# Moving the low-part subtraction of the mixer's weight pairs from GpSimd to the Vector engine

A Trainium2 kernel in raw Bass, reviewed for correctness before it was run.

## The reference

~~~python
import jax, jax.numpy as jnp
from jax import lax
import numpy as np
D_MODEL = 1024
BATCH = 1
SEQ = 512
DEPTH = 1
HEAD_DIM = 64
N_Q_HEADS = D_MODEL // HEAD_DIM
N_KV_HEADS = N_Q_HEADS // 4
D_CONV = D_MODEL
CONV_WIDTH = 3
WINDOW = 128
BLOCK = 128
D_FF = ((8 * D_MODEL // 3 + 127) // 128) * 128
EPS = 1e-6
SPLITS = [D_CONV, D_CONV, D_CONV,
          N_Q_HEADS * HEAD_DIM, N_KV_HEADS * HEAD_DIM, N_KV_HEADS * HEAD_DIM,
          D_MODEL, D_MODEL]
D_IN = sum(SPLITS)
kernel_name = "hybrid_gated_conv_swa_encoder_block"
def rms_norm(x, gain):
    xf = x.astype(jnp.float32)
    y = xf * lax.rsqrt(jnp.mean(xf * xf, axis=-1, keepdims=True) + EPS)
    return (y * gain.astype(jnp.float32)).astype(x.dtype)
def dwconv3(x, w):
    ch = x.shape[-1]
    pad = (CONV_WIDTH - 1) // 2
    return lax.conv_general_dilated(
        x, w.astype(x.dtype)[:, None, :], window_strides=(1,),
        padding=((pad, pad),), dimension_numbers=("NWC", "WIO", "NWC"),
        feature_group_count=ch)
def alibi_slopes(n_heads):
    return jnp.asarray(2.0 ** (-8.0 * np.arange(1, n_heads + 1) / n_heads), dtype=jnp.float32)
def windowed_gqa(q, k, v, sink):
    b, s, _, hd = q.shape
    g = N_Q_HEADS // N_KV_HEADS
    nb = s // BLOCK
    qb = q.reshape(b, nb, BLOCK, N_KV_HEADS, g, hd)
    def band(t):
        tp = jnp.pad(t, ((0, 0), (BLOCK, BLOCK), (0, 0), (0, 0)))
        tp = tp.reshape(b, nb + 2, BLOCK, N_KV_HEADS, hd)
        return jnp.concatenate([tp[:, :-2], tp[:, 1:-1], tp[:, 2:]], axis=2)
    kb, vb = band(k), band(v)
    scores = jnp.einsum('bnqkgd,bnjkd->bkgnqj', qb, kb).astype(jnp.float32)
    scores = scores * (1.0 / np.sqrt(hd)).astype(np.float32)
    blk = jnp.arange(nb)[:, None]
    qpos = blk * BLOCK + jnp.arange(BLOCK)[None, :]
    kpos = (blk - 1) * BLOCK + jnp.arange(3 * BLOCK)[None, :]
    dist = jnp.abs(qpos[:, :, None] - kpos[:, None, :])
    valid = (dist <= WINDOW) & (kpos[:, None, :] >= 0) & (kpos[:, None, :] < s)
    slopes = alibi_slopes(N_Q_HEADS).reshape(N_KV_HEADS, g, 1, 1, 1)
    bias = -slopes * dist.astype(jnp.float32)[None, None]
    scores = jnp.where(valid[None, None], scores + bias[None], -1e30)
    sink_b = sink.astype(jnp.float32).reshape(1, N_KV_HEADS, g, 1, 1, 1)
    m = jnp.maximum(jnp.max(scores, axis=-1, keepdims=True), sink_b)
    p = jnp.exp(scores - m)
    p = p / (jnp.sum(p, axis=-1, keepdims=True) + jnp.exp(sink_b - m))
    out = jnp.einsum('bkgnqj,bnjkd->bnqkgd', p.astype(v.dtype), vb)
    return out.reshape(b, s, N_Q_HEADS * hd)
def token_mixer(h, w_in, conv_w, q_gain, k_gain, sink, w_o):
    b, s, _ = h.shape
    proj = h @ w_in
    cb, cc, cu, q, k, v, ga, gb = jnp.split(proj, np.cumsum(SPLITS)[:-1].tolist(), axis=-1)
    y_a = cb * dwconv3(cc * cu, conv_w)
    q = rms_norm(q.reshape(b, s, N_Q_HEADS, HEAD_DIM), q_gain)
    k = rms_norm(k.reshape(b, s, N_KV_HEADS, HEAD_DIM), k_gain)
    v = v.reshape(b, s, N_KV_HEADS, HEAD_DIM)
    y_b = windowed_gqa(q, k, v, sink)
    merged = jax.nn.sigmoid(ga) * y_a + jax.nn.sigmoid(gb) * y_b
    return merged @ w_o
def conv_ffn(h, w_up, ffn_conv_w, ffn_conv_b, w_down):
    a, gbr = jnp.split(h @ w_up, 2, axis=-1)
    a = dwconv3(a, ffn_conv_w) + ffn_conv_b
    return (jax.nn.gelu(a) * gbr) @ w_down
def setup_inputs(seed: int = 0) -> dict:
    key = jax.random.key(seed)
    ks = jax.random.split(key, 16)
    nrm = jax.random.normal
    f32 = jnp.float32
    L, D = DEPTH, D_MODEL
    return {
        "x": nrm(ks[0], (BATCH, SEQ, D), f32),
        "c": nrm(ks[1], (BATCH, D), f32),
        "w_ada": nrm(ks[2], (L, D, 6 * D), f32) * (0.5 * D ** -0.5),
        "b_ada": nrm(ks[3], (L, 6 * D), f32) * 0.01,
        "norm1_gain": 1.0 + 0.02 * nrm(ks[4], (L, D), f32),
        "w_in": nrm(ks[5], (L, D, D_IN), f32) * D ** -0.5,
        "conv_w": nrm(ks[6], (L, CONV_WIDTH, D_CONV), f32) * CONV_WIDTH ** -0.5,
        "q_gain": 1.0 + 0.02 * nrm(ks[7], (L, HEAD_DIM), f32),
        "k_gain": 1.0 + 0.02 * nrm(ks[8], (L, HEAD_DIM), f32),
        "sink": 0.5 * nrm(ks[9], (L, N_Q_HEADS), f32),
        "w_o": nrm(ks[10], (L, D, D), f32) * D ** -0.5,
        "norm2_gain": 1.0 + 0.02 * nrm(ks[11], (L, D), f32),
        "w_up": nrm(ks[12], (L, D, 2 * D_FF), f32) * D ** -0.5,
        "ffn_conv_w": nrm(ks[13], (L, CONV_WIDTH, D_FF), f32) * CONV_WIDTH ** -0.5,
        "ffn_conv_b": 0.01 * nrm(ks[14], (L, D_FF), f32),
        "w_down": nrm(ks[15], (L, D_FF, D), f32) * D_FF ** -0.5,
    }
def reference(x, c, w_ada, b_ada, norm1_gain, w_in, conv_w, q_gain, k_gain, sink,
              w_o, norm2_gain, w_up, ffn_conv_w, ffn_conv_b, w_down):
    c_act = jax.nn.silu(c)
    for l in range(DEPTH):
        mod = c_act @ w_ada[l] + b_ada[l]
        sh1, sc1, g1, sh2, sc2, g2 = [t[:, None, :] for t in jnp.split(mod, 6, axis=-1)]
        h = rms_norm(x, norm1_gain[l]) * (1.0 + sc1) + sh1
        x = x + g1 * token_mixer(h, w_in[l], conv_w[l], q_gain[l], k_gain[l], sink[l], w_o[l])
        h = rms_norm(x, norm2_gain[l]) * (1.0 + sc2) + sh2
        x = x + g2 * conv_ffn(h, w_up[l], ffn_conv_w[l], ffn_conv_b[l], w_down[l])
    return x
_drawn_inputs = setup_inputs
def setup_inputs(seed=0):
    import zlib
    import numpy as np
    out = dict(_drawn_inputs(seed))
    spreads = {}
    factors = {'b_ada': 4.606,
     'norm1_gain': 7.692,
     'q_gain': 200.0,
     'k_gain': 200.0,
     'sink': 8.0,
     'norm2_gain': 64.0,
     'ffn_conv_b': 200.0}
    for name, (base, spread) in spreads.items():
        noise = np.random.default_rng([zlib.crc32(name.encode()), seed]).standard_normal(out[name].shape)
        drawn = base * np.exp(spread * noise) if base else spread * noise
        out[name] = __import__('jax').numpy.asarray(drawn.astype(out[name].dtype))
    for name, factor in factors.items():
        out[name] = (out[name] * factor).astype(out[name].dtype)
    return out
~~~

## The kernel before

This version passed the check below.

Parts that the change does not touch are left out, as marked.

~~~python
import concourse.bass as bass
from concourse import mybir
from contextlib import ExitStack
import numpy as np
class Tally:
    def __init__(self, eng, sem):
        self.eng, self.sem, self.n, self.turn = eng, sem, 0, 0
    def enter(self, i, per):
        self.start, self.per, self.turn = self.n, per, i * per
    def leave(self, turns):
        assert self.n - self.start == self.per, (self.n - self.start, self.per)
        self.n, self.turn = self.start + turns * self.per, 0
    def inc(self, ins):
        ins.then_inc(self.sem, 1)
        self.n += 1
    def link(self, ins):
        self.inc(ins)
        self.eng.wait_ge(self.sem, self.turn + self.n)
def encoder_block(nc, x, c, w_ada, b_ada, norm1_gain, w_in, conv_w, q_gain, k_gain, sink, w_o,
                  norm2_gain, w_up, ffn_conv_w, ffn_conv_b, w_down, out):
    fp32, f32r = mybir.dt.float32, mybir.dt.float32r
    ALU, ACT, AX = mybir.AluOpType, mybir.ActivationFunctionType, mybir.AxisListType
    MUL, ADD, SUB, MAX = ALU.mult, ALU.add, ALU.subtract, ALU.max
    P = 128
    S, D = x.shape[1], x.shape[2]
    KT = D // P
    NB = S // P
    HD = q_gain.shape[1]
    H = D // HD
    KV = H // 4
    HG = H // KV
    FF = w_down.shape[1]
    FT = FF // P
    PC = 2 * P
    EPS = 1e-6
    BAND = 3 * P
    MASKED = -1e35
    GELU_C, GELU_S = 0.044715, float(np.sqrt(2 / np.pi))
    RS = 1.0 / np.sqrt(HD)
    COL_B, COL_C, COL_U, COL_Q = 0, D, 2 * D, 3 * D
    COL_K = 4 * D
    COL_V = COL_K + KV * HD
    COL_GA = COL_V + KV * HD
    COL_GB = COL_GA + D
    NM = 6
    P_MIX = 0
    P_WO = P_MIX + NM * KV
    P_UP = P_WO + D // PC
    P_DOWN = P_UP + 2 * (FF // PC)
    CH = [8, 8, FT - 16]
    P_END = P_DOWN + len(CH) * (D // PC)
    PA_C, PA_B, PA_G1, PA_G2, PA_CW = 0, KT, 7 * KT, 8 * KT, 9 * KT
    PA_QG, PA_KG = 12 * KT, 12 * KT + 1
    ROWS1 = 12 * KT + 2
    PA_FW, PA_FB = ROWS1, ROWS1 + 3 * FT
    ROWS2 = 4 * FT
    HT = KT // 2
    RING = 8
# ... lines 59 to 63 left out
    with ctx:
        def sb(name, shape, dt=fp32, into=ctx):
            return into.enter_context(nc.sbuf_tensor(name, shape, dt))
        def sem(name):
            return ctx.enter_context(nc.semaphore(name))
# ... lines 69 to 118 left out
        bank = [ctx.enter_context(nc.psum_tensor(f"bank{i}", [P, S], fp32)) for i in range(8)]
        SC, TB, OB, MB = (2, 3), (4, 5), 6, 7
# ... lines 121 to 173 left out
        HS = S // 2
        WO_BANK = [2, 3, 0, 1, 4, 5]
        WO_HALVES = [(0, 6, 6), (0, 7, 7), (1, 6, 4), (1, 7, 5)]
# ... lines 177 to 182 left out
        def half(c):
            return slice(c * HS, (c + 1) * HS)
        def wo_parts(k):
            if k < HT:
                return k_st[:, 0, k, :], k_st[:, 1, k, :]
            return h_hi[:, k, :], h_lo[:, k, :]
        def by_pool(m):
            return m < KT and m % 2 == 1
        def h2_signal(m):
            if by_pool(m):
                return h2_ready_pool, m // 2 + 1
            return h2_ready, m // 2 + 1 if m < KT else m - HT + 1
        def tb(f):
            return (a_buf, b_buf)[f % 4 // 2][:, f % 2, :]
        def at(i, per, n):
            return n if i is None else i * per + n
        TS = [[0, 1], [2, 3, 4], [5, 6, 7], [8, 9]]
        NT = 10
        def kinds(g):
            return "CUBAQG" if g < KV - 1 else "CUBAG"
        def pair_of(g, i):
            return P_MIX + 1 + NM * g + i
        def slots(g):
            return 4 * len(kinds(g))
        SCORE = [(5, 9, 13, 16), (0, 5, 10, 15), (0, 5, 10, 15), (0, 4, 8, 12)]
        TURN = [(11, 15, 18, 21), (6, 11, 16, 21), (6, 11, 16, 21), (6, 10, 14, 17)]
        Q_TURN = (19, 21)
        Q0_TURN = (1, 2)
        K_TURN = {3: (0,), 4: (1, 2), 5: (3,)}
        ADA_TURN = (0, 2)
        GEMV_AT = {n + 1: n for n in range(KT)}
        def pv_slot(g, b):
            return TURN[g][b] + len(TS[b]) - 1
        def q_use(q, u):
            return (0, 2, 6, 10)[q] + u
# ... lines 218 to 223 left out
        STEPS_UP = 8
        block = ctx.enter_context(nc.Block())
        @block.sync
        def _(sp):
            def load(i, per, n, src):
                if n >= 2:
                    sp.wait_ge(lo_ready, at(i, 2 * per, 2 * n - 2))
                sp.dma_start(w_raw[:, n % 2, 0:src.shape[1], :], src).then_inc(w_in_slot[n % 2], 16)
            def parameters():
                rows = KT
# ... lines 234 to 248 left out
            def kvq(t):
                if t >= 4:
                    sp.wait_ge(kv_l, t - 3)
                rows = slice(t * P, (t + 1) * P)
                sp.dma_start(kv_raw[t % 4], w_in[0, rows, COL_K:COL_K + 2 * PC]).then_inc(kvq_in[t % 4], 16)
                sp.dma_start(w_raw[:, 0, t, :], w_in[0, rows, COL_Q:COL_Q + PC]).then_inc(kvq_in[t % 4], 16)
            def ada_tiles(i):
                by_tile = w_ada[0, :, 0:2 * D].rearrange("(k p) (s n) -> p k s n", p=P, s=2)
# ... lines 257 to 272 left out
            COL = {"C": COL_C, "U": COL_U, "B": COL_B, "A": COL_GA, "Q": COL_Q, "G": COL_GB}
# ... lines 274 to 286 left out
            for g in range(KV):
                for i, kind in enumerate(kinds(g)):
                    col = COL[kind] + (g + (kind == "Q")) * PC
                    load(None, 0, pair_of(g, i), wi[:, :, col:col + PC])
                    if i >= 3:
                        ada_load(g, 2 * i - 6)
                        ada_load(g, 2 * i - 5)
                    if i == 0 and g:
                        ada_load(g - 1, 6)
                        ada_load(g - 1, 7)
            for n in range(D // PC):
                load(None, 0, P_WO + n, wo[:, :, n * PC:(n + 1) * PC])
                if n < 2:
                    ada_load(KV - 1, 4 + 2 * n)
                    ada_load(KV - 1, 5 + 2 * n)
            with sp.Fori(1, FF // PC + 1) as j1:
                j = j1 - 1
                for n in range(2):
                    load(j, 2, P_UP + n, wu[:, :, bass.ds(j1 * PC + (n * FF - PC), PC)])
            with sp.Fori(1, 3) as i1:
                i = i1 - 1
                for n in range(6):
                    q, k0 = n // 3, 8 * (n % 3)
                    load(i, 6, P_DOWN + n, wd[:, k0:k0 + CH[n % 3], bass.ds(i1 * (2 * PC) + (q - 2) * PC, PC)])
        @block.gpsimd
        def _(pool):
            steps = Tally(pool, pool_done)
            def low(i, per, n, units=(0, 1)):
                for u in units:
                    pool.wait_ge(hi_ready, at(i, 2 * per, 2 * n + u + 1))
                    pool.tensor_tensor(w_lo[:, n % 2, u], w_raw[:, n % 2, :, u * P:(u + 1) * P],
                                       w_hi[:, n % 2, u], SUB).then_inc(lo_ready, 1)
            def low_by_halves(n, u):
                pool.wait_ge(hi_ready, 2 * n + u + 1)
                for k in (slice(0, HT), slice(HT, KT)):
                    ins = pool.tensor_tensor(w_lo[:, n % 2, u, k, :], w_raw[:, n % 2, k, u * P:(u + 1) * P],
                                             w_hi[:, n % 2, u, k, :], SUB)
                ins.then_inc(lo_ready, 1)
            steps.link(pool.memset(ident[:, :], 0.0))
            pool.affine_select(out=ident[:, :], in_=ident[:, :], compare_op=ALU.not_equal, fill=1.0, base=0,
                               pattern=[[-1, P]], channel_multiplier=1).then_inc(const_done, 1)
            pool.memset(ones[:, :], 1.0).then_inc(const_done, 1)
            pool.iota(ndist[:, :], pattern=[[-1, BAND]], base=P, channel_multiplier=1,
                      allow_small_or_imprecise_dtypes=True).then_inc(const_done, 1)
            pool.wait_ge(dist_done, 1)
            steps.link(pool.affine_select(out=ndist[:, :], in_=ndist[:, :], compare_op=ALU.is_ge, fill=MASKED,
                                          base=2 * P, pattern=[[-1, BAND]], channel_multiplier=1))
            steps.link(pool.affine_select(out=ndist[:, :], in_=ndist[:, :], compare_op=ALU.is_ge, fill=MASKED,
                                          base=0, pattern=[[1, BAND]], channel_multiplier=-1))
            def start_low(t):
                pool.wait_ge(kv_h, t + 1)
                pool.tensor_tensor(kv_lo[:, t, :], kv_raw[t % 4], kv_hi[:, t, :], SUB).then_inc(kv_l, 1)
                pool.wait_ge(*((q0_h, t + 1) if t < KT - 1 else (hi_ready, 2)))
                ins = pool.tensor_tensor(w_lo[:, 0, :, t, :], w_raw[:, 0, t, :].rearrange("p (u n) -> p u n", u=2),
                                         w_hi[:, 0, :, t, :], SUB)
                ins.then_inc(*((q0_l, 1) if t < KT - 1 else (lo_ready, 2)))
            pool.wait_ge(r_copy, 1)
            pool.wait_ge(xt_done, KT)
            for t in range(KT):
                pool.wait_ge(xt_out, t + 1)
                pool.tensor_tensor(hT[:, t, :], xT[:, t, :], a_buf[:, 0, :], MUL).then_inc(xr_pool, 1)
                start_low(t)
            low(None, 0, P_MIX + 1)
            pool.wait_ge(kv_done, NB)
            for h in range(HG):
                slope = float(np.float32(2.0 ** (-8.0 * (h + 1) / H)))
                pool.tensor_scalar(bias[:, h, :], ndist[:, :], slope, 1.0, MUL, MUL).then_inc(bias_done, 1)
            pool.wait_ge(kn_ready, 1)
            low(None, 0, P_MIX + 2)
            for g in range(KV):
                for i in range(2 * len(kinds(g))):
                    if pair_of(g, i // 2) + 2 <= P_WO:
                        low_by_halves(pair_of(g, i // 2) + 2, i % 2)
                    if i == 8 and g < KV - 1:
                        pool.wait_ge(score_free, (g + 1) * NB * HG + 2)
                        pool.tensor_scalar(bias[:, :, :], bias[:, :, :], 2.0 ** (-8 * HG // H), 1.0,
                                           MUL, MUL).then_inc(bias_done, 1)
            pool.wait_ge(s_done, KV * NB * HG)
            for k in range(KT - 2):
                hi, lo = wo_parts(k)
                if k < HT:
                    pool.wait_ge(mix_free, k + 3)
                    pool.tensor_scalar(hi, merged[:, k, :], 1.0, 1.0, MUL, MUL).then_inc(m_hi_pool, 1)
                    pool.wait_ge(m_hi_pool, k + 1)
                else:
                    pool.wait_ge(m_hi, k - HT + 1)
                pool.tensor_tensor(lo, merged[:, k, :], hi, SUB).then_inc(m_lo, 1)
            for n in range(P_WO + 1, P_UP + 1):
                low(None, 0, n)
            for f in range(1, KT, 2):
                pool.wait_ge(h2_f, f // 2 + 1)
                pool.tensor_tensor(h_lo[:, f, half(0)], tb(f)[:, half(0)], h_hi[:, f, half(0)],
                                   SUB).then_inc(h2_ready_pool, 1)
            low(None, 0, P_UP + 1)
            with pool.Fori(0, FF // PC) as j:
                for n in range(2):
                    low(j, 2, P_UP + n + 2)
            for n in range(P_DOWN + 2, P_END):
                low(None, 0, n)
        @block.scalar
        def _(act):
            steps = Tally(act, act_done)
            def high(i, per, n, units=(0, 1)):
                act.wait_ge(w_in_slot[n % 2], at(i, 16 * per // 2, in_slot(n)))
                if n >= 2:
                    act.wait_ge(units_done, at(i, 2 * per, 2 * n - 3 + units[-1]))
                for u in units:
                    act.activation(w_hi[:, n % 2, u], w_raw[:, n % 2, :, u * P:(u + 1) * P],
                                   ACT.Copy).then_inc(hi_ready, 1)
            act.wait_ge(c_t, 1)
            act.activation(c_act[:, 1, :], bank[5][:, 0:KT], ACT.Tanh, scale=0.5).then_inc(c_th, 1)
            def table_of_roots():
                act.activation(st[:, 5, 15:16], ones[:, 0:1], ACT.Sqrt)
            act.wait_ge(const_done, 2)
            table_of_roots()
            for b in range(NB):
                act.wait_ge(x_in[b], 16)
                act.activation(h_hi[:, 2 * b:2 * b + 2, :].rearrange("p k n -> p (k n)"), x_nat[:, b, :], ACT.Square,
# ... lines 405 to 412 left out
            def start_high(t):
                act.wait_ge(kvq_in[t % 4], 32 * (t // 4) + 32)
                act.activation(kv_hi[:, t, :], kv_raw[t % 4], ACT.Copy).then_inc(kv_h, 1)
                ins = act.activation(w_hi[:, 0, :, t, :], w_raw[:, 0, t, :].rearrange("p (u n) -> p u n", u=2), ACT.Copy)
                ins.then_inc(*((q0_h, 1) if t < KT - 1 else (hi_ready, 2)))
            def h_high(t):
                act.wait_ge(amp_done, t // 2 + 1)
                act.wait_ge(xr_pool, t + 1)
                act.activation(h_hi[:, t, :], hT[:, t, :], ACT.Identity, bias=mod[:, t:t + 1],
                               scale=amp[:, 0, t:t + 1]).then_inc(h_h, 1)
                if t:
                    act.wait_ge(h_ready, t)
                act.activation(bank[OB][:, :], hT[:, t, :], ACT.Identity, bias=mod[:, t:t + 1],
                               scale=amp[:, 0, t:t + 1]).then_inc(h_f, 1)
            def first_product(i):
# ... lines 428 to 460 left out
            def query(q, u):
                unit(pair_of(q - 1, 4) if q else 0, u)
                if q:
                    act.wait_ge(s_done, q * NB * HG)
                for o in range(2):
                    r = slice(o * HD, (o + 1) * HD)
                    act.activation(q_st[r, 2 * u + o, :], bank[u][r, :], ACT.Copy).then_inc(q_hi, 1)
                if q == 1:
# ... lines 469 to 479 left out
            for b in range(NB):
                act.wait_ge(kn_ready, b + 1)
                act.activation(v_st[:, b, :, 0, :], v_heads(b), ACT.Copy).then_inc(v_high, 1)
            root(None, 0, 2, NB * HG, 1, 2)
            def key_high(j):
                act.wait_ge(kt_done, j + 1)
                act.activation(k_st[:, 0, j, :], bank[OB + j % 2][:, :], ACT.Identity,
                               scale=c_act[:, 1, 0:1]).then_inc(kh_done, 1)
            for g in range(KV):
                def conv_c(u):
                    unit(pair_of(g, 0), u)
                    act.wait_ge(mix_free, g * 2 + 1 + u)
                    act.activation(a_buf[:, u, :], bank[u][:, :], ACT.Copy).then_inc(g_act, 1)
                def exps(b):
                    w = BAND if 0 < b < NB - 1 else 2 * P
                    act.wait_ge(shift_ready, g * NB + (b + 1))
                    for h in range(HG):
                        act.activation(prob[:, b % 2, h, 0:w], prob[:, b % 2, h, 0:w], ACT.Exp,
                                       bias=sm[:, 1, b, h:h + 1], accum_out=sm[:, 3, b, h:h + 1]).then_inc(exp_done, 1)
                    act.activation(sm[:, 4, b, :], sm[:, 2, b, :], ACT.Exp).then_inc(exp_done, 1)
                def normalise(b):
                    w = P * len(TS[b])
                    act.wait_ge(n_ready, g * NB + (b + 1))
                    for h in range(HG):
                        act.activation(prob[:, b % 2, h, 0:w], prob[:, b % 2, h, 0:w], ACT.Identity,
                                       scale=sm[:, 5, b, h:h + 1]).then_inc(p_ready, 1)
# ... lines 506 to 517 left out
                def gate(kind, u):
                    unit(pair_of(g, kinds(g).index(kind)), u)
                    if kind == "A":
                        act.wait_ge(mix_free, g * 2 + 1 + u)
# ... lines 522 to 524 left out
                for slot in range(slots(g) + 1):
# ... lines 526 to 533 left out
                    i, u = slot // 4 - 1 + (slot % 4) // 2, (slot // 2 + 1) % 2
                    kind = kinds(g)[i] if slot >= 2 and slot % 2 == 0 else None
                    if kind == "C":
                        conv_c(u)
# ... lines 538 to 552 left out
                    if kind and pair_of(g, i) + 2 <= P_WO:
                        high(None, 0, pair_of(g, i) + 2, (u,))
            act.wait_ge(units_done, 2 * P_WO)
            for k in range(HT, KT):
                act.wait_ge(mix_free, k + 3)
# ... lines 558 to 577 left out
            def h2_high(m):
                c, f = m // KT, m % KT
                act.wait_ge(t2_done, m + 1)
                act.activation(h_hi[:, f, half(c)], tb(f)[:, half(c)], ACT.Identity,
                               bias=mod[:, 3 * KT + f:3 * KT + f + 1]).then_inc(h2_h, 1)
                if by_pool(m):
                    act.activation(tb(f)[:, half(c)], tb(f)[:, half(c)], ACT.Identity,
                                   bias=mod[:, 3 * KT + f:3 * KT + f + 1]).then_inc(h2_f, 1)
            square_half(0)
            square_half(1)
# ... lines 588 to 597 left out
            with act.Fori(0, FF // PC) as j:
                U = 2 * P_UP
# ... lines 600 to 638 left out
        def _(pe):
# ... lines 640 to 670 left out
            for t in range(KT):
                first, last = t == 0, t == KT - 1
                pe.wait_ge(h_h, t + 1)
                pe.wait_ge(*((q0_l, t + 1) if not last else (lo_ready, 2)))
                for u in range(2):
                    pe.matmul(bank[u][:, :], w_hi[:, 0, u, t, :], h_hi[:, t, :], start=first, stop=False)
# ... lines 677 to 725 left out
            for g in range(KV):
                def unit_waits(i, u):
                    pe.wait_ge(lo_ready, 2 * pair_of(g, i) + u + 1)
                    kind = kinds(g)[i]
                    if kind == "C" and g:
                        pe.wait_ge(g_act, act_drains(g - 1, "G", u))
                    if kind == "C" and not g or kind == "G" and g < KV - 1:
                        q = g + 1 if kind == "G" else 0
                        pe.wait_ge(q_sq, 2 * q + u + 1)
                        pe.wait_ge(q_lo, HG * q + 2 * u + 2)
                    if kind == "U":
                        pe.wait_ge(g_act, act_drains(g, "C", u))
# ... lines 738 to 747 left out
                def scores(b, hs):
                    j0, j1 = max(b - 1, 0) * P, min(b + 2, NB) * P
                    for h in hs:
                        if b == 0 and h == 0:
                            pe.wait_ge(kl_done, g + 1)
                        pe.wait_ge(q_lo, g * HG + (h + 1))
                        pe.wait_ge(score_free, g * (NB * HG) + (b * HG + h + 1))
                        dst = bank[SC[h % 2]][:, 0:j1 - j0]
                        for p in range(2):
# ... lines 757 to 760 left out
                def turn(b, i):
                    t = TS[b][i]
                    pe.wait_ge(p_ready, g * (NB * HG) + (b * HG + HG))
                    pe.wait_ge(t_free, g * NT + (t + 1))
                    for h in range(HG):
# ... lines 766 to 783 left out
                for slot in range(slots(g)):
# ... lines 785 to 812 left out
                    unit_half(slot // 4, slot // 2 % 2, slot % 2)
            def tile_k(n, u, k, dst, rhs, k_off, first, last, t=slice(0, S)):
                hi, lo = rhs(k_off + k)
                return three(bank[dst][:, t], w_hi[:, n % 2, u, k, :], w_lo[:, n % 2, u, k, :],
# ... lines 817 to 821 left out
            def pair(i, per, n, banks, rhs, kn=8, k_off=0, first=True, last=True, between=None):
                for u in range(2):
                    pe.wait_ge(lo_ready, at(i, 2 * per, 2 * n + u + 1))
                    for k in range(kn):
                        mm = tile_k(n, u, k, banks[u], rhs, k_off, first and k == 0, last and k == kn - 1)
                        if between and (u, k) == (1, 3):
                            between()
                    mm.then_inc(units_done, 1)
            pe.wait_ge(score_free, 2 + KV * NB * HG)
            pe.wait_ge(lo_ready, 2 * P_WO + 2)
            for k in range(KT):
                pe.wait_ge(*((m_lo, k + 1) if k < KT - 2 else (m_lo_dve, k + 3 - KT)))
# ... lines 834 to 852 left out
            for i, (c, f, dst) in enumerate(WO_HALVES):
                if c == 1:
                    pe.wait_ge(b_free, 2)
                pe.wait_ge(lo_ready, 2 * P_WO + f + 1)
                for k in range(KT):
                    mm = tile_k(P_WO + f // 2, f % 2, k, dst, wo_parts, 0, k == 0, k == KT - 1, half(c))
# ... lines 859 to 863 left out
            pe.wait_ge(a_free, 2)
            pe.wait_ge(lo_ready, 2 * P_UP + 2)
            for c in range(2):
                for k in range(KT):
# ... lines 868 to 908 left out
        def _(dve):
# ... lines 910 to 912 left out
            def from_root(i, per, n, cols, dst, fold=1.0, signal=None):
# ... lines 914 to 919 left out
                if signal:
                    ins.then_inc(signal, 1)
                else:
                    steps.link(ins)
            for u in range(2):
                dve.memset(pad_f[:, u * (S + 2):(u + 1) * (S + 2)], 0.0).then_inc(mix_free, 1)
# ... lines 926 to 946 left out
            def mods(i):
# ... lines 948 to 954 left out
                for u in range(2):
                    t = 2 * i + u
                    ins = dve.scalar_tensor_tensor(amp[:, 0, t:t + 1], sums[:, 1, u:u + 1], par[:, PA_G1 + t:PA_G1 + t + 1],
                                                   amp[:, 1, t:t + 1], MUL, ADD)
                    ins.then_inc((amp_half, amp_done)[u], 1)
            def h_low(t):
                dve.wait_ge(h_f, t + 1)
                dve.tensor_tensor(h_lo[:, t, :], bank[OB][:, :], h_hi[:, t, :], SUB).then_inc(h_ready, 1)
            dve.wait_ge(dve_done, steps.n)
            gemv0(0, range(2))
# ... lines 965 to 984 left out
            def query_low(q, u):
                dve.wait_ge(q_sq, 2 * q + u + 1)
                for o in range(2):
                    r, w = slice(o * HD, (o + 1) * HD), slice((1 - o) * HD, (2 - o) * HD)
                    dve.tensor_tensor(q_st[w, 2 * u + o, :], bank[u][r, :], q_st[r, 2 * u + o, :],
                                      SUB).then_inc(q_lo, 1)
            def query_sums(q, u):
                dve.wait_ge(ssq_done, q * 2 + (u + 1))
# ... lines 993 to 996 left out
                if u:
                    dve.wait_ge(m_free, q_use(q, 1) + 1)
                    variance(NB * HG, st[:, 0, :], 1.0 / HD)
            def query_norm(q):
                from_root(None, 0, 2 + q, NB * HG, sm[:, 6, :, :].rearrange("p b h -> p (b h)"), RS)
            def ada_sums(c, a):
                dve.wait_ge(mod_done, 2 * c + a + 1)
                dve.tensor_reduce(st[:, 7, a * HT:(a + 1) * HT],
                                  bank[MB][:, :].rearrange("p (f n) -> p f n", n=P), AX.X, ADD).then_inc(m_free, 1)
                if a:
# ... lines 1007 to 1009 left out
            def gemv(c, k):
                dve.wait_ge(ada_in[k % 2], 16 * (c * HT + k // 2) + 16)
                if k == 0:
                    dve.tensor_scalar(acc[:, :], ada[:, 0, :], c_act[:, 0, 0:1], None, MUL).then_inc(ada_begun, 1)
# ... lines 1014 to 1035 left out
            for b in range(NB):
                dve.wait_ge(v_high, b + 1)
                dve.tensor_tensor(v_st[:, b, :, 1, :], v_heads(b), v_st[:, b, :, 0, :],
                                  SUB).then_inc(score_free if b < 2 else t_free, 1)
            query_norm(0)
            def key_low(j):
                dve.wait_ge(kh_done, j + 1)
                dve.wait_ge(kq_done, 1)
                dve.scalar_tensor_tensor(k_st[:, 1, j, :], bank[OB + j % 2][:, :], c_act[:, 1, 0:1], k_st[:, 0, j, :],
                                         MUL, SUB).then_inc(kl_done, 1)
            dve.wait_ge(sink_in, 16)
            for g in range(KV):
                def take(b, hs):
                    w = P * len(TS[b])
                    c0 = P if b == 0 else 0
                    for h in hs:
                        dve.wait_ge(s_done, g * (NB * HG) + (b * HG + h + 1))
                        if b == 0 and h == 0:
                            dve.wait_ge(bias_done, g + HG)
                        dve.scalar_tensor_tensor(prob[:, b % 2, h, 0:w], bank[SC[h % 2]][:, 0:w], sm[:, 6, b, h:h + 1],
                                                 bias[:, h, c0:c0 + w], MUL, ADD).then_inc(score_free, 1)
                def shift(b):
                    w = P * len(TS[b])
                    dve.wait_ge(score_free, g * (NB * HG) + (b * HG + HG + 2))
                    steps.link(dve.tensor_reduce(sm[:, 0, b, :], prob[:, b % 2, :, 0:w], AX.X, MAX))
                    steps.link(dve.tensor_tensor(sm[:, 0, b, :], sm[:, 0, b, :], sink_b[:, bass.ds(g * HG, HG)], MAX))
                    steps.link(dve.tensor_scalar(sm[:, 1, b, :], sm[:, 0, b, :], -1.0, None, MUL))
                    dve.tensor_tensor(sm[:, 2, b, :], sm[:, 1, b, :], sink_b[:, bass.ds(g * HG, HG)],
                                      ADD).then_inc(shift_ready, 1)
                def row_factors(b):
                    dve.wait_ge(exp_done, (g * NB + b + 1) * (HG + 1))
                    steps.link(dve.tensor_tensor(sm[:, 5, b, :], sm[:, 3, b, :], sm[:, 4, b, :], ADD))
                    dve.reciprocal(sm[:, 5, b, :], sm[:, 5, b, :]).then_inc(n_ready, 1)
                def turned_low(ts):
                    for t in ts:
                        dve.wait_ge(pt_h, g * NT + (t + 1))
                        dve.tensor_tensor(pt_lo[:, t % 2, :], bank[TB[t % 2]][:, :], pt_hi[:, t % 2, :],
                                          SUB).then_inc(t_free, 1)
                def heads_out(b):
                    dve.wait_ge(out_low, g * (2 * NB) + (2 * b + 2))
                    for o in range(2):
                        dst = y_buf[o * HD:(o + 1) * HD, :, b * P:(b + 1) * P]
                        by_parity = bank[OB][0:HD, :].rearrange("p (u o q) -> p u o q", u=2, o=2)
                        dve.tensor_tensor(dst, by_parity[:, :, o, :],
                                          dst, ADD).then_inc(o_free, 1)
                def conv_in(u):
                    dve.wait_ge(units_done, 2 * pair_of(g, 1) + u + 1)
                    dve.wait_ge(g_act, act_drains(g, "C", u))
                    dve.tensor_tensor(pad[u][:, 1:S + 1], bank[u][:, :], a_buf[:, u, :], MUL).then_inc(g_dve, 1)
                def taps(u):
                    def w(tap):
                        return par[:, bass.ds(g * 2 + (PA_CW + tap * KT + u), 1)]
                    dve.wait_ge(g_dve, g * 4 + (u + 1))
                    steps.link(dve.tensor_scalar(a_buf[:, u, :], pad[u][:, 0:S], w(0), None, MUL))
                    for tap in (1, 2):
                        steps.link(dve.scalar_tensor_tensor(a_buf[:, u, :], pad[u][:, tap:tap + S], w(tap),
                                                            a_buf[:, u, :], MUL, ADD))
                def conv_out(u):
                    dve.wait_ge(units_done, 2 * pair_of(g, 2) + u + 1)
                    dve.scalar_tensor_tensor(a_buf[:, u, :], bank[u][:, :], 0.5, a_buf[:, u, :],
                                             MUL, MUL).then_inc(g_dve, 1)
                def gate_a(u):
                    dve.wait_ge(g_dve, g * 4 + (u + 3))
                    dve.wait_ge(g_act, act_drains(g, "A", u))
                    dve.scalar_tensor_tensor(a_buf[:, u, :], b_buf[:, u, :], 1.0, a_buf[:, u, :],
                                             ADD, MUL).then_inc(ma_done, 1)
                def merge(u):
                    dve.wait_ge(g_act, act_drains(g, "G", u))
                    dve.wait_ge(ma_done, g * 2 + (u + 1))
                    steps.link(dve.scalar_tensor_tensor(b_buf[:, u, :], b_buf[:, u, :], 1.0, y_buf[:, u, :], ADD, MUL))
                    dve.scalar_tensor_tensor(merged[:, bass.ds(g * 2 + u, 1), :].rearrange("p a n -> p (a n)"),
                                             b_buf[:, u, :], 0.5, a_buf[:, u, :], MUL, ADD).then_inc(mix_free, 1)
                for slot in range(slots(g) + 1):
                    if g == 0 and slot in K_TURN:
                        for j in K_TURN[slot]:
                            key_low(j)
                    for b in range(NB):
                        if slot == SCORE[g][b] + 3:
                            row_factors(b)
                        if slot == TURN[g][b]:
                            turned_low(TS[b][:2])
                        if slot == TURN[g][b] + 1:
                            turned_low(TS[b][2:])
                    for b in range(NB):
                        if slot == SCORE[g][b]:
                            take(b, (0, 1))
                        if slot == SCORE[g][b] + 1:
                            take(b, (2, 3))
                            shift(b)
                    i, u = slot // 4 - 1 + (slot % 4) // 2, (slot // 2 + 1) % 2
                    kind = kinds(g)[i] if slot >= 2 and slot % 2 == 0 else None
                    if kind == "U":
                        conv_in(u)
                        taps(u)
                    if kind == "B":
                        conv_out(u)
                    if kind == "Q":
                        query_low(g + 1, u)
                    if g < KV - 1 and slot in Q_TURN:
                        query_sums(g + 1, Q_TURN.index(slot))
                    if g < KV - 1 and slot == Q_TURN[1] + 1:
                        query_norm(g + 1)
                    if g and slot in ADA_TURN:
                        ada_sums(g - 1, ADA_TURN.index(slot))
                    for b in range(NB):
                        if slot == pv_slot(g, b) + 1:
                            heads_out(b)
                    if kind == "A":
                        gate_a(u)
                    if kind and slot // 2 - 1 in GEMV_AT:
                        gemv(g, GEMV_AT[slot // 2 - 1])
                dve.wait_ge(o_free, (g + 1) * (2 * NB))
                merge(0)
                merge(1)
            steps.link(dve.scalar_tensor_tensor(amp[:, 1, :], mod[:, 4 * KT:5 * KT], 1.0, par[:, PA_G2:PA_G2 + KT],
                                                ADD, MUL))
            for k in range(KT - 2, KT):
                dve.wait_ge(m_hi, k - HT + 1)
                dve.tensor_tensor(h_lo[:, k, :], merged[:, k, :], h_hi[:, k, :], SUB).then_inc(m_lo_dve, 1)
            for f in range(KT - 1):
                if f < KT - 2:
                    dve.wait_ge(units_done, 2 * P_WO + f + 1)
                    dve.scalar_tensor_tensor(xT[:, f, :], bank[WO_BANK[f]][:, :], mod[:, 2 * KT + f:2 * KT + f + 1],
                                             xT[:, f, :], MUL, ADD).then_inc(b_free if f in (4, 5) else x2_done, 1)
                if f in (1, 3):
# ... lines 1161 to 1168 left out
            def residual_half(i):
# ... lines 1170 to 1172 left out
                else:
                    dve.wait_ge(units_done, 2 * P_WO + f + 1)
                dve.scalar_tensor_tensor(xT[:, f, half(c)], bank[src][:, half(c)], mod[:, 2 * KT + f:2 * KT + f + 1],
                                         xT[:, f, half(c)], MUL, ADD).then_inc(x2_half, 1)
# ... lines 1177 to 1203 left out
            def h2_low(m):
                c, f = m // KT, m % KT
                dve.wait_ge(h2_h, m + 1)
                dve.scalar_tensor_tensor(h_lo[:, f, half(c)], tb(f)[:, half(c)],
                                         mod[:, 3 * KT + f:3 * KT + f + 1], h_hi[:, f, half(c)],
                                         ADD, SUB).then_inc(h2_ready, 1)
            residual_half(0)
            sum_of(0)
# ... lines 1212 to 1232 left out
            with dve.Fori(0, FF // PC) as j:
# ... lines 1234 to 1254 left out
                for u in range(2):
# ... lines 1256 to 1258 left out
                    steps.link(dve.tensor_scalar(hi, y_buf[:, u, :], 1.0, None, MUL))
                    dve.tensor_tensor(lo, y_buf[:, u, :], hi, SUB).then_inc(ffn_tiles, 1)
                steps.leave(FF // PC)
            with dve.Fori(0, 2) as i:
# ... lines 1263 to 1270 left out
def square_add(dve, f, sum_done, y_buf, b_buf, ADD):
    if f == 0:
        return
    if f == 1:
        ins = dve.tensor_tensor(y_buf[:, 0, :], b_buf[:, 0, :], b_buf[:, 1, :], ADD)
    else:
        dve.wait_ge(sum_done, f - 1)
        ins = dve.tensor_tensor(y_buf[:, 0, :], y_buf[:, 0, :], b_buf[:, f % 2, :], ADD)
    ins.then_inc(sum_done, 1)
_INS = ["x", "c", "w_ada", "b_ada", "norm1_gain", "w_in", "conv_w", "q_gain", "k_gain", "sink", "w_o",
        "norm2_gain", "w_up", "ffn_conv_w", "ffn_conv_b", "w_down"]
def kernel(**inputs):
# ... lines 1283 to 1288 left out
    for name in _INS:
        a = _np.ascontiguousarray(inputs[name])
        arrays[f"in_{name}_dram"] = a
        args.append(nc.dram_tensor(f"in_{name}_dram", a.shape, _mybir.dt.from_np(a.dtype), kind="ExternalInput").ap())
    shape = inputs["x"].shape
    out = nc.dram_tensor("out_0_dram", shape, _mybir.dt.float32, kind="ExternalOutput").ap()
# ... lines 1295 to 1298 left out
~~~

## The change

Each weight pair is split into a rounded high part made by ScalarE and a low part, `w_raw - w_hi`. For pairs 3 to `P_WO` the change makes that subtraction on the Vector engine in the group loop, one unit per slot, through a new `weights_low(n, u)`. GpSimd keeps pairs 0 to 2, the per-group scaling of `bias`, and everything from `P_WO + 1` on. It resumes after `pool.wait_ge(lo_ready, 2 * P_WO + 2)`, so `lo_ready` keeps counting two increments per pair.

~~~diff
--- before.py
+++ after.py
@@ -315,14 +315,8 @@
                 for u in units:
                     pool.wait_ge(hi_ready, at(i, 2 * per, 2 * n + u + 1))
                     pool.tensor_tensor(w_lo[:, n % 2, u], w_raw[:, n % 2, :, u * P:(u + 1) * P],
                                        w_hi[:, n % 2, u], SUB).then_inc(lo_ready, 1)
-            def low_by_halves(n, u):
-                pool.wait_ge(hi_ready, 2 * n + u + 1)
-                for k in (slice(0, HT), slice(HT, KT)):
-                    ins = pool.tensor_tensor(w_lo[:, n % 2, u, k, :], w_raw[:, n % 2, k, u * P:(u + 1) * P],
-                                             w_hi[:, n % 2, u, k, :], SUB)
-                ins.then_inc(lo_ready, 1)
             steps.link(pool.memset(ident[:, :], 0.0))
             pool.affine_select(out=ident[:, :], in_=ident[:, :], compare_op=ALU.not_equal, fill=1.0, base=0,
                                pattern=[[-1, P]], channel_multiplier=1).then_inc(const_done, 1)
             pool.memset(ones[:, :], 1.0).then_inc(const_done, 1)
@@ -353,15 +347,12 @@
                 pool.tensor_scalar(bias[:, h, :], ndist[:, :], slope, 1.0, MUL, MUL).then_inc(bias_done, 1)
             pool.wait_ge(kn_ready, 1)
             low(None, 0, P_MIX + 2)
             for g in range(KV):
-                for i in range(2 * len(kinds(g))):
-                    if pair_of(g, i // 2) + 2 <= P_WO:
-                        low_by_halves(pair_of(g, i // 2) + 2, i % 2)
-                    if i == 8 and g < KV - 1:
-                        pool.wait_ge(score_free, (g + 1) * NB * HG + 2)
-                        pool.tensor_scalar(bias[:, :, :], bias[:, :, :], 2.0 ** (-8 * HG // H), 1.0,
-                                           MUL, MUL).then_inc(bias_done, 1)
+                if g < KV - 1:
+                    pool.wait_ge(score_free, (g + 1) * NB * HG + 2)
+                    pool.tensor_scalar(bias[:, :, :], bias[:, :, :], 2.0 ** (-8 * HG // H), 1.0,
+                                       MUL, MUL).then_inc(bias_done, 1)
             pool.wait_ge(s_done, KV * NB * HG)
             for k in range(KT - 2):
                 hi, lo = wo_parts(k)
                 if k < HT:
@@ -370,8 +361,9 @@
                     pool.wait_ge(m_hi_pool, k + 1)
                 else:
                     pool.wait_ge(m_hi, k - HT + 1)
                 pool.tensor_tensor(lo, merged[:, k, :], hi, SUB).then_inc(m_lo, 1)
+            pool.wait_ge(lo_ready, 2 * P_WO + 2)
             for n in range(P_WO + 1, P_UP + 1):
                 low(None, 0, n)
             for f in range(1, KT, 2):
                 pool.wait_ge(h2_f, f // 2 + 1)
@@ -1081,8 +1073,12 @@
                 def conv_in(u):
                     dve.wait_ge(units_done, 2 * pair_of(g, 1) + u + 1)
                     dve.wait_ge(g_act, act_drains(g, "C", u))
                     dve.tensor_tensor(pad[u][:, 1:S + 1], bank[u][:, :], a_buf[:, u, :], MUL).then_inc(g_dve, 1)
+                def weights_low(n, u):
+                    dve.wait_ge(hi_ready, 2 * n + u + 1)
+                    dve.tensor_tensor(w_lo[:, n % 2, u], w_raw[:, n % 2, :, u * P:(u + 1) * P], w_hi[:, n % 2, u],
+                                      SUB).then_inc(lo_ready, 1)
                 def taps(u):
                     def w(tap):
                         return par[:, bass.ds(g * 2 + (PA_CW + tap * KT + u), 1)]
                     dve.wait_ge(g_dve, g * 4 + (u + 1))
@@ -1126,8 +1122,10 @@
                     kind = kinds(g)[i] if slot >= 2 and slot % 2 == 0 else None
                     if kind == "U":
                         conv_in(u)
                         taps(u)
+                    if kind and pair_of(g, i) + 2 <= P_WO:
+                        weights_low(pair_of(g, i) + 2, u)
                     if kind == "B":
                         conv_out(u)
                     if kind == "Q":
                         query_low(g + 1, u)
~~~

## The check

The check is the build for the chip, then a run in the instruction-level simulator with its race detector on. The run must end, and the outputs must be finite and agree with the reference within bounds. The ways it can end:

A. it passes
B. a data race: two accesses to the same memory (SBUF, PSUM or DRAM) that nothing orders, a PSUM bank conflict among them
C. a semaphore race: a wait that different increments can meet, or an increment or clear that is not ordered with a wait and can change what the wait sees
D. deadlock or hang: instructions wait on each other for ever, whether the build finds the cycle, the simulator stops, or the run times out
E. NaN or inf turns up in an output or on the way
F. wrong values: finite, but they differ from the reference by more than the check allows
G. a read of memory that was never written or still holds another tile's data, or an access out of bounds
H. the build refuses the kernel: no space, an operand or instruction that the hardware rules do not allow, or a check of the builder such as low-precision accumulation
I. the chip stops the program with an error

## The review, before the run

**Counts.** `KT = 8`, `KV = 4`, `NM = 6`, so `P_WO = 24` and `pair_of(g, i) = 1 + 6g + i`. The guard `pair_of(g, i) + 2 <= P_WO` gives pairs 3 to 24, each once per `u`. Unit `(i, u)` falls in slot `4i + 2 + 2u`, at most 24, which `range(slots(g) + 1)` includes. GpSimd gives 6 increments (pairs 0, 1, 2) and the Vector engine 44, so `lo_ready` reaches 50 = `2 * P_WO + 2`. The total is right.

**Handover back to GpSimd.** `pool.wait_ge(lo_ready, 2 * P_WO + 2)` puts every Vector increment before GpSimd's `low` of pair 25. Safe.

**Handover from GpSimd to the Vector engine.** This place deserves the least trust.
- GpSimd makes increments 5 and 6 in `low(None, 0, P_MIX + 2)`. The Vector engine is meant to make 7 in `weights_low(3, 0)`, at slot 2 of group 0.
- Its only new wait is `dve.wait_ge(hi_ready, 2 * n + u + 1)`, which is `hi_ready >= 7`. That is ScalarE's `high` of pair 3, unit 0.
- That `high` waits for `units_done >= 3` (pair 1, unit 0 finished) and for load 3, which waits only for `lo_ready >= 4`.
- `hi_ready >= 7` proves that the high part of pair 2 exists, not that GpSimd has subtracted it.
- After pair 2, GpSimd's next signals are through `lo_ready`, and then through `bias_done` much later. The first bias wait, `g + HG = 4`, is met by increments made before `low` of pair 2.
- An ordering would therefore need someone upstream to have waited for `lo_ready >= 5` or 6. PE's first such wait in the shown code is pair 2 at slot 4, and SP's is load 4. Neither comes before `weights_low(3, 0)`.

So increments 5 and 6 from GpSimd and the first from the Vector engine are unordered. PE's wait `2 * pair_of(g, i) + u + 1 = 5` can be met by `weights_low(3, 0)` while `w_lo[:, 0, 0]` is not yet written. Load 4's `lo_ready >= 6` can be met by both units of pair 3, letting the DMA overwrite `w_raw[:, 0]` under GpSimd's read.

Ordinary timing probably makes GpSimd first, but no wait says so. Before the change one in-order engine made every increment. Elsewhere the kernel separates producers: `m_lo` and `m_lo_dve`, `h2_ready` and `h2_ready_pool`.

**Deadlock.**
- `weights_low(n + 2, u)` needs ScalarE's `high` in the same slot. That needs PE's unit `n`, finished one slot earlier, and load `n + 2`, which needs lows through pair `n`, done two pairs earlier.
- The `ada` loads interleaved on SP need `gemv` steps that precede the dependent slot. In group 0, load 7 waits for pair 5 (slots 10 and 12) and feeds slot 18.
- In group 3, load 24 waits for pair 22 (slots 6 and 8) and feeds slot 14.
- `take`, `shift` and `row_factors` come before `weights_low` in a slot, so the shown ScalarE waits do not close a cycle. The omitted ScalarE lines leave a small doubt.

**Buffers, apart from the handover.** `w_lo[n % 2, u]` is rewritten only after PE's use of pair `n - 2`: `units_done`, then `high`, then `hi_ready`. `w_raw` is read after ScalarE saw the load's semaphore, and reloaded only after `lo_ready`.

**Bias.** GpSimd still waits for `score_free >= (g + 1) * NB * HG + 2`, so all 16 takes of the group are done. The next group's `take` waits for `bias_done >= g + HG`. Safe.

**Shapes and numerics.** Both forms subtract the same operands into the same tile, the old one in two halves over `k`, the new one as one `[128, 8, 128]` view. All operands are in SBUF and nothing new is read uninitialised. The Trainium skill's SBUF page says a two-input Vector instruction contends with a GpSimd instruction that reads SBUF; that costs time, not correctness.

Chances: A 17%, B 5%, C 70%, D 4%, E 0.5%, F 1.5%, G 0.5%, H 1%, I 0.5%.

Forecast: C

## The result

The version failed with a semaphore race.

~~~text
SemaphoreRace: DVE (I-4807) increments semaphore 125:lo_ready from 6 to 7 and is not ordered after SP (I-135)'s wait for it >= 6, which can be met by Pool (I-415) (incremented it to 5), Pool (I-417) (incremented it to 6) and also by Pool (I-415) (incremented it to 5) and this update: on hardware the wait may pass after either.
~~~

## The repair

A later version passed the same check. Against the failing version:

~~~diff
--- before.py
+++ after.py
@@ -1070,18 +1070,19 @@
                         by_parity = bank[OB][0:HD, :].rearrange("p (u o q) -> p u o q", u=2, o=2)
                         dve.tensor_tensor(dst, by_parity[:, :, o, :],
                                           dst, ADD).then_inc(o_free, 1)
                 def conv_in(u):
                     dve.wait_ge(units_done, 2 * pair_of(g, 1) + u + 1)
                     dve.wait_ge(g_act, act_drains(g, "C", u))
                     dve.tensor_tensor(pad[u][:, 1:S + 1], bank[u][:, :], a_buf[:, u, :], MUL).then_inc(g_dve, 1)
                 def weights_low(n, u):
                     dve.wait_ge(hi_ready, 2 * n + u + 1)
+                    dve.wait_ge(lo_ready, 2 * n + u)
                     dve.tensor_tensor(w_lo[:, n % 2, u], w_raw[:, n % 2, :, u * P:(u + 1) * P], w_hi[:, n % 2, u],
                                       SUB).then_inc(lo_ready, 1)
                 def taps(u):
                     def w(tap):
                         return par[:, bass.ds(g * 2 + (PA_CW + tap * KT + u), 1)]
                     dve.wait_ge(g_dve, g * 4 + (u + 1))
                     steps.link(dve.tensor_scalar(a_buf[:, u, :], pad[u][:, 0:S], w(0), None, MUL))
                     for tap in (1, 2):
                         steps.link(dve.scalar_tensor_tensor(a_buf[:, u, :], pad[u][:, tap:tap + S], w(tap),
@@ -1117,37 +1118,37 @@
                             take(b, (0, 1))
                         if slot == SCORE[g][b] + 1:
                             take(b, (2, 3))
                             shift(b)
                     i, u = slot // 4 - 1 + (slot % 4) // 2, (slot // 2 + 1) % 2
                     kind = kinds(g)[i] if slot >= 2 and slot % 2 == 0 else None
                     if kind == "U":
                         conv_in(u)
                         taps(u)
-                    if kind and pair_of(g, i) + 2 <= P_WO:
-                        weights_low(pair_of(g, i) + 2, u)
                     if kind == "B":
                         conv_out(u)
                     if kind == "Q":
                         query_low(g + 1, u)
                     if g < KV - 1 and slot in Q_TURN:
                         query_sums(g + 1, Q_TURN.index(slot))
                     if g < KV - 1 and slot == Q_TURN[1] + 1:
                         query_norm(g + 1)
                     if g and slot in ADA_TURN:
                         ada_sums(g - 1, ADA_TURN.index(slot))
                     for b in range(NB):
                         if slot == pv_slot(g, b) + 1:
                             heads_out(b)
                     if kind == "A":
                         gate_a(u)
                     if kind and slot // 2 - 1 in GEMV_AT:
                         gemv(g, GEMV_AT[slot // 2 - 1])
+                    if kind and pair_of(g, i) + 2 <= P_WO:
+                        weights_low(pair_of(g, i) + 2, u)
                 dve.wait_ge(o_free, (g + 1) * (2 * NB))
                 merge(0)
                 merge(1)
             steps.link(dve.scalar_tensor_tensor(amp[:, 1, :], mod[:, 4 * KT:5 * KT], 1.0, par[:, PA_G2:PA_G2 + KT],
                                                 ADD, MUL))
             for k in range(KT - 2, KT):
                 dve.wait_ge(m_hi, k - HT + 1)
                 dve.tensor_tensor(h_lo[:, k, :], merged[:, k, :], h_hi[:, k, :], SUB).then_inc(m_lo_dve, 1)
             for f in range(KT - 1):
~~~

## Which parts matter

Each of these was run through the same check:

- only the part of the repair at lines 1079 to 1079 (from `dve.tensor_tensor(w_lo[:, n % 2, u], w_raw[:, n % 2, :, u * P:(u + 1) `) of the failing version: passed the check
- only the part of the repair at lines 1126 to 1127 (from `if kind and pair_of(g, i) + 2 <= P_WO:`) of the failing version: deadlocked ("DeadlockException: Deadlock detected! / simulate(): machine quiescent with 8 timeline(s) still parked — deadlock: /   core 0 I-141: parked on SemWait { wait: SyncWait { sync_type: semaphore, id: 125, ant_name: Some("lo_ready"), wait_mode: sem_ge_imm, wait_value: Some(8), wait_reg: None }, receive_overhead_ns: 0 }")
- only the part of the repair at lines 1145 to 1145 (from `dve.wait_ge(o_free, (g + 1) * (2 * NB))`) of the failing version: failed with a semaphore race, as before

## Why

**The fault.** `lo_ready` counts finished low parts, two per weight pair. Its readers treat the value as naming which pairs are finished. Before the change only GpSimd, in its program order, incremented it. The change gives increments 7 to 50 to the Vector engine and does not order the first of them after GpSimd's sixth.

**The arithmetic.**
- Pair 0 brings the count to 2 (`start_low` ends with an increment of 2).
- `low(None, 0, P_MIX + 1)` brings it to 4.
- `low(None, 0, P_MIX + 2)` makes 5 and 6, for units 0 and 1 of pair 2. These match the message's I-415 and I-417.
- The Vector engine's first call is `weights_low(3, 0)`, at slot 2 of group 0. Its only new wait is `dve.wait_ge(hi_ready, 2 * n + u + 1)`, that is `hi_ready >= 7`.

ScalarE's `high` for that unit needs load 3, which waits for `lo_ready >= 4`, and `units_done >= 3`. Neither depends on pair 2's low parts.

The wait in the message is `sp.wait_ge(lo_ready, at(i, 2 * per, 2 * n - 2))`. For load 4 it is `lo_ready >= 6`, and it is meant to say that both low parts of pair 2 exist. The count can reach 6 as 4 + I-415 + I-417. It can also reach 6 as 4 + I-415 + the Vector engine's increment. In the second case unit 1 of pair 2 has not been subtracted, yet load 4 may overwrite `w_raw[:, 0]`, which GpSimd still has to read.

In the simulated run GpSimd came first: the Vector engine's update went "from 6 to 7". The checker objects because nothing enforces that order.

**What repairs it.** The single line `dve.wait_ge(lo_ready, 2 * n + u)`, applied alone, passed. For `weights_low(3, 0)` it demands `lo_ready >= 6`. At that point only GpSimd's increments can supply 6, so the Vector engine can no longer help to meet a wait for 5 or 6. This is a cure and not a silencing: every value again means that all earlier units are finished.

From `weights_low(3, 1)` on, all new increments up to 50 come from the Vector engine itself, so by count the wait then adds only its own earlier work to GpSimd's six. Whether a wait on the first call alone would satisfy the check is not run.

**What does not matter.** Moving the call to the end of the slot is not needed.
- The added call alone left the old call in place, so the unguarded call at slot 2 remained. It failed with a semaphore race, as before. Each unit would also have been counted twice in `lo_ready`, so this run does not test the move by itself.
- The removal alone left no call to `weights_low` at all. SP issues load 5 after load 4, and load 5 waits for `lo_ready >= 8`. Increments 7 and 8 would have come from the Vector engine's calls at slots 2 and 4 of group 0, which no longer existed. The tool names I-141, parked on a wait value of 8; that this is SP's load 5 is inferred from the value and from I-135 being SP's wait for 6. This deadlock belongs to the partial edit, not to the original fault.
- The move without the new wait, that is, removal and addition together, is not run.

**Not settled.** The message shows the second GpSimd increment unordered against the Vector engine. That the first is unordered too follows from the shown code but is not stated by the tool. PE's wait for 5, for pair 2 unit 0, looks exposed in the same way; the tool stopped at SP's wait.

## On a chip

It could do harm on a chip: load 4 could overwrite `w_raw[:, 0]` while GpSimd still reads it for pair 2, and the weights' low part would be silently wrong. This rests on the code, on the message's "on hardware the wait may pass after either", and on the Trainium skill's architecture overview, which says that engines run in parallel and synchronise only through semaphores. Nothing shown says how often GpSimd would be late enough.

## The review in hindsight

The review found the cause and chose the right letter. The deciding step was "`hi_ready >= 7` proves that the high part of pair 2 exists, not that GpSimd has subtracted it". It followed that wait back through `high`, `units_done` and load 3, and found nothing that needs `lo_ready` to be 5 or 6.

It also named the wait the tool reported, load 4's `lo_ready >= 6`, and the buffer at risk. Its remark that ordinary timing makes GpSimd first agrees with the update going "from 6 to 7".

One step was narrower than it should have been: "can be met by both units of pair 3". The easier mixture is GpSimd's first increment for pair 2 plus one unit of pair 3, which is the set the tool printed. Trying each prefix of GpSimd's increments with each prefix of the Vector engine's would have shown it. The conclusion is unaffected.

## What to carry to other kernels

When the increments of one counting semaphore pass from one engine to another, and a wait names a count that a mixture of the two engines' increments can reach with work missing, a correct total is not enough: order the new engine's first increment after the old engine's last. Check each handover in both directions; here GpSimd's resumption was guarded by a wait on `lo_ready` and the Vector engine's start was not. For each wait near the boundary, ask whether some prefix of one engine's increments plus some prefix of the other's reaches the value with work missing. A wait by the new engine on the same semaphore, for the value just below its own increment, passed here.
